# A change to a kernel

A Trainium2 kernel in raw Bass. Each change is traced through the code before it is run; then its result is given, and at the end why.

## The inputs

From the reference program:

~~~python
D_MODEL = 1024
BATCH = 1
SEQ = 256
DEPTH = 2
N_EVEN = (DEPTH + 1) // 2
N_ODD = DEPTH // 2
CHUNK = 64
CONV_K = 4
LN_EPS = 1e-5
NORM_EPS = 1e-6
RET_H = 4
RET_DK = D_MODEL // 8
RET_DV = D_MODEL // 4
ROPE_BASE = 10000.0
ML_H = 4
ML_DK = D_MODEL // 8
ML_DV = D_MODEL // 4
GLA_H = 4
GLA_DK = D_MODEL // 8
GLA_DV = D_MODEL // 4
GLA_RANK = 16
GLA_TAU = 16.0
SSD_HEADDIM = 64
SSD_DINNER = D_MODEL
SSD_H = SSD_DINNER // SSD_HEADDIM
SSD_GROUPS = 4
SSD_HPG = SSD_H // SSD_GROUPS
SSD_N = 128
N_EXPERTS = 16
N_EXPERT_GROUPS = 4
EXPERTS_PER_GROUP = N_EXPERTS // N_EXPERT_GROUPS
TOP_K = 2
GROUP_SCORE_TOPK = 2
D_FF = D_MODEL // 2
DEEPNORM_ALPHA = (2.0 * DEPTH) ** 0.25
DEEPNORM_BETA = (8.0 * DEPTH) ** -0.25
RET_SPLITS = (RET_H * RET_DK, RET_H * RET_DK, RET_H * RET_DV, RET_H * RET_DV)
ML_SPLITS = (ML_H * ML_DK, ML_H * ML_DK, ML_H * ML_DV, ML_H * ML_DV, ML_H, ML_H)
P_AB = sum(RET_SPLITS) + sum(ML_SPLITS)
MIX_AB = RET_H * RET_DV + ML_H * ML_DV
~~~

The reference program's inputs, by name, type and shape:

~~~text
x: float32 [1, 256, 1024]
positions: int32 [1, 256]
w_in_ab: float32 [1, 1024, 6152]
ret_norm_g: float32 [1, 1024]
ml_conv_w: float32 [1, 4, 1024]
ml_conv_b: float32 [1, 1024]
ml_b_i: float32 [1, 4]
ml_b_f: float32 [1, 4]
ml_norm_g: float32 [1, 1024]
w_out_ab: float32 [1, 2048, 1024]
w_in_cd: float32 [1, 1024, 6176]
gla_w_alpha: float32 [1, 16, 512]
gla_b_alpha: float32 [1, 512]
gla_norm_g: float32 [1, 1024]
ssd_conv_w: float32 [1, 4, 2048]
ssd_conv_b: float32 [1, 2048]
ssd_dt_bias: float32 [1, 16]
ssd_a_log: float32 [1, 16]
ssd_d: float32 [1, 16]
ssd_norm_g: float32 [1, 1024]
w_out_cd: float32 [1, 2048, 1024]
w_router: float32 [1024, 16]
b_router: float32 [16]
moe_w_gate: float32 [2, 16, 1024, 512]
moe_w_up: float32 [2, 16, 1024, 512]
moe_w_down: float32 [2, 16, 512, 1024]
ln_mix_g: float32 [2, 1024]
ln_mix_b: float32 [2, 1024]
ln_ffn_g: float32 [2, 1024]
ln_ffn_b: float32 [2, 1024]
~~~

## The kernel

This version passes the check below. Parts that the changes do not touch are left out, as marked.

~~~python
from contextlib import ExitStack
import numpy as np
import concourse.bass as bass
from concourse import mybir
F32 = mybir.dt.float32
I32 = mybir.dt.int32
ALU = mybir.AluOpType
ACT = mybir.ActivationFunctionType
AX = mybir.AxisListType
P = 128
SEQ = 256
TB = SEQ // P
D = 1024
KC = D // P
UNIT = 512
HEADS = 4
# ... lines 17 to 23 left out
SSD_HD = 64
GLA_RANK = 16
MIX = 2048
CAUSAL = SEQ + P
# ... lines 28 to 49 left out
LOG_GAMMA = [float(np.log(1.0 - 2.0 ** (-5.0 - h))) for h in range(HEADS)]
C_ID, C_FREQ, C_CAP = 0, 128, 129
# ... lines 52 to 55 left out
C_ALL = C_RES + P
def shape_constants():
    c = np.zeros((P, C_ALL), np.float32)
    c[:, C_ID:C_ID + P] = np.eye(P)
# ... lines 60 to 84 left out
LAYER_UNITS = len(AB_UNITS) + OUT_UNITS
# ... lines 86 to 88 left out
def build(nc, a, out):
    with ExitStack() as ctx:
        def sb(name, shape, dt=F32):
            return ctx.enter_context(nc.sbuf_tensor(name, shape, dt))
        def sem(name):
            return ctx.enter_context(nc.semaphore(name))
        ctx.enter_context(nc.allow_non_contiguous_dma(reason="a few small parameter loads"))
        bank = [ctx.enter_context(nc.psum_tensor(f"bank{i}", [P, 512], F32)) for i in range(8)]
        ring = sb("ring", [P, RING, KC * UNIT])
        consts = sb("consts", [P, C_ALL])
# ... lines 99 to 101 left out
        tok = sb("tok", [P, 4, TB, D])
# ... lines 103 to 109 left out
        w_alpha = sb("w_alpha", [GLA_RANK, HEADS * DK])
# ... lines 111 to 115 left out
        edge = sb("edge", [P, 2, HEADS])
        hits = sb("hits", [P, TB, 25])
        low = sb("low", [P, TB])
        ml_bias = sb("ml_bias", [HEADS, 2])
# ... lines 120 to 125 left out
        gate_row = spare[0:16, 2 * CAUSAL:2 * CAUSAL + 5 * SEQ].rearrange("p (r n) -> p r n", n=SEQ)
        ones_col = sb("ones_col", [P, 1])
        gate_col = sb("gate_col", [P, 2, TB, 16])
# ... lines 129 to 138 left out
        ones_row = ones_col[0:16, 0:1].to_broadcast([16, SEQ])
        ident = consts[:, C_ID:C_ID + P]
        residual = consts[:, C_RES:C_RES + P]
        cap = consts[:, C_CAP:C_CAP + CAUSAL]
        cmask = consts[:, C_MASK:C_MASK + CAUSAL]
        dist = consts[:, C_DIST:C_DIST + CAUSAL]
        fold = consts[:, C_FOLD:C_FOLD + 2 * EXPERTS]
        zero_row = cap[0:1, 0:P]
# ... lines 147 to 157 left out
        xdt = tok[:, 0, :, :]
# ... lines 159 to 161 left out
        weight_mix = [[by_chunk(x[:, 4 * i:4 * i + 4, :], SEQ) for i in range(2)]
                      for x in (rows_of(tok[:, 2, :, :]), feat[:, 0:8, :])]
        conv_raw = rows_of(tok[:, 3, :, :])
        token_mix = (token_mix, [by_chunk(conv_raw[:, r:r + 2, :], P) for r in (0, 2, 4, 6)])
        dec = yT[:, 0:6, :].rearrange("p a t -> p (a t)").rearrange("p (r n) -> p r n", n=CAUSAL)
        by_head = lambda x: x.rearrange("p a t -> p (a t)").rearrange("p (r n) -> p r n", n=CAUSAL)
        ssd_dec = (spare[:, 0:4 * CAUSAL].rearrange("p (r n) -> p r n", n=CAUSAL), tok[:, 1, :, :].rearrange("p a t -> p (a t)")[:, 0:4 * CAUSAL]
                   .rearrange("p (r n) -> p r n", n=CAUSAL))
        inv_rms = feat[:, 6:8, :]
# ... lines 171 to 176 stand in the diff
        sil = flat(feat[:, 8:10, :])
        hid = flat(feat[:, 10:12, :])
        hid_t = flat(feat[:, 12:14, :]).rearrange("p (k n) -> p k n", n=P)
        ye = feat[:, 14:22, :].rearrange("p (t a) n -> p t (a n)", t=TB)
        selw = feat[:, 22, :].rearrange("p (t n) -> p t n", t=TB)
        selw_t = feat[:, 23, :].rearrange("p (t n) -> p t n", t=TB)
        sel = tok[:, 1, 0, :].rearrange("p (t e n) -> p t e n", t=TB, n=SLOTS)
# ... lines 184 to 199 left out
        early = ((as_unit(yT[:, 0:8, :]), as_unit(yT[:, 8:16, :])), (as_unit(tok[:, 0, :, :]), as_unit(tok[:, 3, :, :])),
                 (spare[:, :].rearrange("p (k n) -> p k n", n=FF), as_unit(tok[:, 2, :, :])))
        EARLY = len(early)
        early_rows = tok[:, 1, 1, :].rearrange("p (k n) -> p k n", n=FF)
        EARLY_IN = 16 * (2 * EARLY + 1)
        lnp = tok[:, 2, :, :]
        ready = [sem(f"bank{i}_ready") for i in range(8)]
        stored = [sem(f"bank{i}_stored") for i in range(8)]
# ... lines 208 to 231 left out
        dec_arg = sem("dec_arg")
# ... lines 233 to 238 left out
        gate_a = sem("gate_a")
# ... lines 240 to 254 left out
        cum_in = sem("cum_in")
        cum_used = sem("cum_used")
        sq_arg = sem("sq_arg")
        sq_ready = sem("sq_ready")
# ... lines 259 to 264 stand in the diff
        first_done = sem("first_done")
        product_done = sem("product_done")
        first_copied = sem("first_copied")
        copied = sem("copied")
# ... lines 269 to 290 left out
            def claim(self, eng, i, b, k):
                if k:
                    eng.wait_ge(self.stored[b], i * MORE_USES[b] + k)
        uses = [0] * 8
        plan = {}
# ... lines 296 to 298 left out
        def job(name, *banks):
            plan[name] = {b: uses[b] for b in banks}
            for b in banks:
                uses[b] += 1
                behind[name, b], fast_uses[b] = fast_uses[b], 0
# ... lines 304 to 345 left out
        for n in range(2):
            pair_job(f"ab{n}")
        job("gate_sum", 4)
        job("gates", 5)
# ... lines 350 to 356 stand in the diff
        for hd in range(2):
            job(f"y_ret{hd}", 6 + hd % 2)
        for hd in range(2, 4):
            job(f"s_ret{hd}", 4 + hd % 2)
        for hd in range(2, 4):
# ... lines 362 to 364 left out
        for hd in range(2):
            job(f"s_ml{hd}", 4 + hd % 2)
        for hd in range(2):
            job(f"y_ml{hd}", 6 + hd % 2)
        for hd in range(2, 4):
            job(f"s_ml{hd}", 4 + hd % 2)
        for hd in range(2, 4):
# ... lines 372 to 386 left out
        for hd in range(2):
            job(f"s_gla{hd}", 4 + hd % 2)
        for hd in range(2):
            job(f"y_gla{hd}", 6 + hd % 2)
        for hd in range(2, 4):
            job(f"s_gla{hd}", 4 + hd % 2)
        for hd in range(2, 4):
# ... lines 394 to 411 left out
        def wait_ready(eng, name, b):
            eng.wait_ge(ready[b], plan[name][b] + 1)
        def wait_stored(eng, name, b):
            eng.wait_ge(stored[b], plan[name][b] + 1)
# ... lines 416 to 420 left out
        def freed(n, half=1):
            layer, u = divmod(n, LAYER_UNITS + MOE_UNITS)
            if u < 12:
                name = ("ab", "cd")[layer] + str(u)
# ... lines 425 to 446 left out
        par_list = [
            (consts[:, C_CAP:], a["consts"][:, C_CAP:]),
            (pos_i, a["positions"].to_broadcast([P, SEQ])),
# ... lines 450 to 460 left out
            (tail_ab[:, :, 0:2 * HEADS], a["w_in_ab"][0, :, AB_TAIL:AB_TAIL + 2 * HEADS].rearrange("(k p) n -> p k n", p=P)),
            (w_router[:, :, :], a["w_router"].rearrange("(p k) n -> p k n", p=P)),
            (b_router[:, :], a["b_router"].rearrange("(o n) -> o n", o=1).to_broadcast([P, EXPERTS])),
# ... lines 464 to 469 left out
        second_list = [
# ... lines 471 to 476 left out
            (ssd_d[:, :], a["ssd_d"].to_broadcast([P, SSD_HEADS])),
        ]
        LATE_UNITS = ("ab8", "ab9", "ab10", "ab11", "cd10", "cd11")
        def unit_of(name):
            return unit_no(("ab", "cd").index(name[:2]), int(name[2:]))
# ... lines 482 to 490 left out
        def place(name, t, c):
            if name in tok_sets:
                i, half = tok_sets[name]
                return tok[:, i, t, half * 512 + c * SEQ:half * 512 + (c + 1) * SEQ]
# ... lines 495 to 504 left out
        def _(sp):
# ... lines 506 to 508 left out
            sp.dma_start(consts[:, 0:C_CAP], a["consts"][:, 0:C_CAP]).then_inc(ident_in, 16)
# ... lines 510 to 519 left out
            for layer, (units, w_out) in enumerate(((AB_UNITS, "w_out_ab"), (CD_UNITS, "w_out_cd"))):
                for u, (name, c0) in enumerate(units):
# ... lines 522 to 534 left out
                n0 = unit_no(layer, LAYER_UNITS)
# ... lines 536 to 540 left out
                def stream_two(n, k, src, half, es=range(2)):
                    for e in es:
                        rows = slice(half * k // 2, (half + 1) * k // 2)
                        if half and n + e == n0 + 6 * EARLY_PAIR + EARLY:
# ... lines 545 to 548 left out
                def stream_part(i, j):
                    src, _, k = pair[j]
                    if i == PAIRS - 1 and j == 4:
                        for c in range(k):
                            for e in range(2):
                                n = n0 + 6 * i + j + e
# ... lines 555 to 559 left out
                    for half in range(2):
                        stream_two(n0 + 6 * i + j, k, src[layer, 2 * i:2 * i + 2], half, es)
                def stream_quarters():
                    n = n0 + 6
# ... lines 564 to 578 left out
                for half in range(2):
                    stream_two(n0, KC, gate[layer, 0:2], half)
# ... lines 581 to 589 left out
                for half in range(2):
                    stream_two(n0 + 2, KC, up[layer, 0:2], half)
                sp.wait_ge(out_used, layer * (OUT_UNITS - 1) + 2)
                fetch_early(0, 0)
                for half in range(2):
                    stream_two(n0 + 4, FF // P, down[layer, 0:2], half)
# ... lines 596 to 607 left out
                with sp.If(load > SLOTS):
                    at = n0 + 6 * (PAIRS - 2)
# ... lines 610 to 613 left out
                    with sp.Fori(0, PASSES - 1) as p:
                        with sp.Fori(0, QUADS) as i:
                            for half in range(2):
                                sp.wait_ge(more.slots, p * PAIRS + i * 2 + (half + 1))
                                for j, (src, e, k) in enumerate(pair):
                                    n = n0 + j
# ... lines 620 to 622 left out
                    for j, (src, e, k) in enumerate(pair):
                        sp.dma_start(slot(n0 + j, k), src[layer, 2 * (PAIRS - 2) + e]) \
                            .then_inc(more.full[(n0 + j) % RING], 16)
# ... lines 626 to 637 left out
        def _(pool):
# ... lines 639 to 641 left out
            for dst, src in par_list[2:PAR_FIRST]:
                pool.dma_start(dst, src).then_inc(rows_in, 16)
            def mix_weights(name):
                unit, w = fast[name], unit_weights(name)
                pool.wait_ge(weights_mixed, 3 * unit + 1)
                nc.gpsimd.tensor_tensor(w[:, 0:4, SEQ:], w[:, 0:4, SEQ:], w[:, 0:4, 0:SEQ], ALU.subtract) \
# ... lines 648 to 653 stand in the diff
                if n == 1:
                    for k in plan["ffn0"]:
                        wait_ready(pool, "ffn0", k)
                elif n == 3:
# ... lines 658 to 660 left out
                else:
                    mix_weights("cd2")
                    pool.wait_ge(gate_ok, 2)
                    pool.dma_start(cum_out, gate_row[0:SSD_HEADS, 3, :]).then_inc(cum_stored, 16)
                    for unit in ("cd3", "cd4", "cd5"):
                        mix_weights(unit)
                    pool.wait_ge(cum_stored, 16)
                    pool.wait_ge(product_done, 5 * fast["cd5"] + 5)
                    for half in range(2):
                        if half:
                            mix_weights("cd10")
                            pool.wait_ge(cum_used, 1)
                        rows = cum_out[half * KC:(half + 1) * KC, :].rearrange("(o h) t -> o (h t)", o=1)
                        pool.dma_start(cum_rows.rearrange("p r n -> p (r n)"), rows.to_broadcast([P, KC * SEQ])) \
                            .then_inc(cum_in, 16)
                    mix_weights("cd11")
                    pool.wait_ge(cum_used, 2)
                pool.dma_start(lnp[:, 0, :], a[g][l:l + 1, :].to_broadcast([P, D])).then_inc(ln_in, 16)
                pool.dma_start(lnp[:, 1, :], a[b][l:l + 1, :].to_broadcast([P, D])).then_inc(ln_in, 16)
# ... lines 680 to 686 left out
        def _(pe):
            def claim(name, b):
                if plan[name][b]:
                    pe.wait_ge(stored[b], plan[name][b])
                units = behind[name, b]
                if units and b in (1, 2):
                    pe.wait_ge(combined, 3 * units - (2 if b == 1 else 0))
                elif units:
                    pe.wait_ge(copied, 3 * (units if (units - 1) % 2 == (b == 3) else units - 1))
            def mm(o, l, r, start=True, stop=True):
                return nc.tensor.matmul(o, l, r, start=start, stop=stop)
            def turn_h(tag):
                for t in range(TB):
                    pe.wait_ge(x_in[t], 16)
                    for j in range(2):
                        for q, b in enumerate(plan[f"{tag}{j}"]):
# ... lines 703 to 718 left out
            def feature_unit(name, n, columns, qs=range(2), lead=None):
                unit_in(n)
                w = ring[:, n % RING, :].rearrange("p (k n) -> p k n", k=KC)
                for q in qs:
                    b = list(plan[name])[q]
                    claim(name, b)
                    for m in (2 * q, 2 * q + 1):
                        for k in range(KC):
# ... lines 727 to 730 left out
                            last = mm(bank[b][:, (m % 2) * SEQ:(m % 2 + 1) * SEQ], columns(w, k, m), hT[:, k, :],
                                      k == 0, k == KC - 1)
                    last.then_inc(ready[b], 1)
            def token_unit(name, n, ts=range(TB), ks=range(KC)):
                unit_in(n)
                w = ring[:, n % RING, :].rearrange("p (k n) -> p k n", k=KC)
                for t in ts:
                    b = list(plan[name])[t]
                    for k in ks:
# ... lines 740 to 743 left out
                        last = mm(bank[b][:, :], hT[:, k, t * P:(t + 1) * P], w[:, k, :], k == 0, k == KC - 1)
# ... lines 745 to 804 left out
            def weights_out(layer, u, t, ks=range(4), halves=range(2), done=False):
# ... lines 806 to 808 left out
                for k in ks:
                    if k == 2 and t == 0:
                        rest_in(n)
                    for half in halves:
# ... lines 813 to 815 left out
                        last = mm(bank[b][:, :], yT[:, 4 * u + k, t * P:(t + 1) * P],
# ... lines 817 to 822 left out
            def y_turn(layer, n):
# ... lines 824 to 828 left out
                src = tok[:, 1 if n < 2 else 3, :, :]
                for q, b in enumerate(plan[name]):
# ... lines 831 to 837 left out
            def values(name, b, n_prob, v, start_cols=0, width=DV, n_heads=1, den=None, tell=True, slots=None):
                for t in range(TB):
                    for j in range(t + 1):
                        lhs = slots[:, t * P:(t + 1) * P] if j == 0 else slots[:, SEQ:SEQ + P]
                        last = mm(bank[b][:, t * DV + start_cols:t * DV + start_cols + width], lhs, v(j),
                                  j == 0, j == t)
                return last
            def score_group(b, kk, qq, parts, start=True, stop=True):
                for j in range(2):
                    last = mm(bank[b][:, j * SEQ:j * SEQ + SEQ - j * P], kk[parts, j * P:(j + 1) * P],
# ... lines 848 to 850 left out
            def keep_busy(b, count):
                for _ in range(count):
                    mm(bank[b][:, 0:SEQ], w_logit[:, 0:4, :].rearrange("p k n -> p (k n)"),
# ... lines 854 to 861 left out
            for (src, n_rows), b in zip(((rows_ab, ROWS_AB["n"]), (rows_cd, ROWS_CD["n"])), plan["params"]):
                claim("params", b)
                nc.tensor.transpose(bank[b][:, 0:n_rows], src[:, :], consts[0:n_rows, C_ID:C_ID + n_rows]) \
# ... lines 865 to 867 left out
            def column_groups(name, w):
                b = first_of(name)
                claim(name, b)
                for q in range(2):
                    for j in range(4):
                        last = mm(bank[b][SLOTS * j:SLOTS * (j + 1), 0:SEQ], w[:, 4 * q + j, :], hT[:, 4 * q + j, :],
                                  q == 0, q == 1)
                last.then_inc(ready[b], 1)
            def fold_groups(name, of, count):
# ... lines 877 to 879 left out
                for q in range(2):
                    last = mm(bank[b][0:count, q * SEQ:(q + 1) * SEQ], fold[:, q * count:(q + 1) * count], sums4)
                last.then_inc(ready[b], 1)
            column_groups("gate_sum", tail_ab)
            def gate_turns():
                b0 = first_of("gate_cols")
                claim("gate_cols", b0)
                pe.wait_ge(gate_ok, 1)
                for q, row in enumerate((2, 4)):
                    for t in range(TB):
                        last = nc.tensor.transpose(bank[b0][:, (q * TB + t) * 16:(q * TB + t) * 16 + HEADS],
# ... lines 891 to 903 stand in the diff
                pe.wait_ge(fix_in, 1)
                mm(bank[b0][:, 0:4 * EXPERTS], all_ones, route[:, 4:6, :, :].rearrange("p a t e -> p (a t e)")) \
                    .then_inc(ready[b0], 1)
            def s_ret(hd):
# ... lines 908 to 911 left out
                for j in range(2):
                    for c in range(2):
                        last = mm(bank[b][:, j * SEQ:j * SEQ + SEQ - j * P],
# ... lines 915 to 917 left out
            def y_ret(hd):
# ... lines 919 to 923 left out
                values("", b, 0, lambda j: tok[:, 0, j, hd * DV:(hd + 1) * DV],
# ... lines 925 to 931 left out
            def y_ml(hd):
# ... lines 933 to 938 left out
                for t in range(TB):
                    for j in range(t + 1):
                        mm(bank[bd][:, 400 + t:401 + t],
                           slots[:, t * P:(t + 1) * P] if j == 0 else slots[:, SEQ:SEQ + P], ones_col[:, :],
                           j == 0, j == t)
                values("", b, 0, lambda j: tok[:, 2, j, hd * DV:(hd + 1) * DV], slots=slots) \
                    .then_inc(ready[b], 1)
            first_product("ab2", unit_no(0, 2))
            fold_groups("gates", "gate_sum", HEADS)
# ... lines 948 to 990 left out
            def turn_z(layer, t):
                for half in range(2):
                    wait_stored(pe, f"mix{layer}", 2 * t + half)
                for q, b in enumerate(plan[f"turn{layer}{t}"]):
# ... lines 995 to 998 left out
            def router(layer, t):
                claim(f"router{layer}{t}", 6)
                pe.wait_ge(fix_ready, layer + 1)
                for q, b in enumerate(plan[f"turn{layer}{t}"]):
                    wait_stored(pe, f"turn{layer}{t}", b)
                    for j in range(4):
                        last = mm(bank[6][SLOTS * j:SLOTS * (j + 1), 0:P], w_logit[:, 4 * q + j, :],
                                  zT[t][:, 4 * q + j, :], q == 0, q == 1)
                last.then_inc(ready[6], 1)
            def logits(layer, t):
                claim(f"logits{layer}{t}", 7)
                wait_stored(pe, f"router{layer}{t}", 6)
                mm(bank[7][:, 0:EXPERTS], stage[t], fold[:, 0:EXPERTS]).then_inc(ready[7], 1)
            def ranks(layer, t):
                claim(f"rank{layer}{t}", 6)
                pe.wait_ge(rank_in, TB * layer + t + 1)
                mm(bank[6][:, 0:EXPERTS], cmask[:, 0:P], route[:, 2, t, :])
                mm(bank[6][:, EXPERTS:2 * EXPERTS], all_ones, route[:, 2, t, :]).then_inc(ready[6], 1)
            def pull(layer, half, t, j):
# ... lines 1018 to 1023 left out
                for c in range(2):
                    last = mm(bank[b][:, c * SEQ:(c + 1) * SEQ], h[:, t, 2 * j + c:D:KC],
# ... lines 1026 to 1067 left out
            def dense_pair(b, rows, wt, chunks, cols=slice(0, FF), mid=None):
                for k in range(chunks):
                    for e in range(2):
                        last = mm(bank[b][e * 2 * SLOTS:(e + 1) * 2 * SLOTS, :], rows(k, e), wt[e](k)[:, cols],
# ... lines 1072 to 1086 left out
            def experts(layer):
                n0 = unit_no(layer, LAYER_UNITS)
# ... lines 1089 to 1095 left out
                def weights(pair, j, k):
# ... lines 1097 to 1099 left out
                    n = n0 + 6 * pair + j
# ... lines 1101 to 1111 left out
                def by_halves(b, k, wt, cols):
                    for z in range(TB):
                        for e in range(2):
                            g = 2 * z + e
                            last = mm(bank[b][SLOTS * g:SLOTS * (g + 1), :],
# ... lines 1117 to 1252 left out
            def more_experts(layer, it, i):
                w = mores[layer]
                n0 = unit_no(layer, LAYER_UNITS)
# ... lines 1256 to 1298 left out
            def overflow(layer, pending, load):
                more = mores[layer]
                n0 = unit_no(layer, LAYER_UNITS)
                with pe.If(load > SLOTS):
# ... lines 1303 to 1312 left out
                    for j in range(6):
                        pe.wait_ge(more.full[(n0 + j) % RING], 16 * ((PASSES - 1) * PAIRS + 1))
# ... lines 1315 to 1367 left out
            def y_gla(hd):
# ... lines 1369 to 1373 left out
                values("", b, 0, lambda j: tok[:, 0, j, hd * DV:(hd + 1) * DV],
# ... lines 1375 to 1412 left out
            def y_ssd(g):
# ... lines 1414 to 1419 left out
                for c in range(2):
                    if c == 0:
                        pe.wait_ge(prob_ready, HEADS + g + 1)
# ... lines 1423 to 1433 left out
            def sq_ssd(g):
# ... lines 1435 to 1437 left out
                for c in range(2):
                    last = mm(bank[b][:, 0:SEQ], all_ones, yT[:, KC + 2 * g + c, :], c == 0, c == 1)
# ... lines 1440 to 1481 left out
        def _(act):
            steps = [0]
            roots = [0]
            def step(ins):
                ins.then_inc(act_step, 1)
                steps[0] += 1
# ... lines 1488 to 1498 left out
            def token_unit(name, f, ts=range(TB)):
                i, half = tok_sets[name]
                for t in ts:
                    b = list(plan[name])[t]
                    wait_ready(act, name, b)
                    fn(tok[:, i, t, half * 512:(half + 1) * 512], bank[b][:, :], f).then_inc(stored[b], 1)
# ... lines 1505 to 1513 left out
            def activate(name, f):
                i, half = tok_sets[name]
                for t in range(TB):
                    wait_unit(act, name, t)
                    x = tok[:, i, t, half * 512:(half + 1) * 512]
# ... lines 1519 to 1526 left out
            def conv_end(first, ms, n_done):
                for i, m in enumerate(ms):
                    act.wait_ge(conv_sum, n_done + i + 1)
                    fn(feat[:, first + m, :], feat[:, first + m, :], ACT.Silu).then_inc(conv_done, 1)
            def root(e, src, t=None):
# ... lines 1532 to 1536 left out
                step(fn(rstd[:, r], src[:, r], ACT.Ln, bias=eps[:, e:e + 1]))
                settle()
                fn(rstd[:, r], rstd[:, r], ACT.Exp, scale=-0.5).then_inc(rstd_ready, 1)
            def y_turns(layer, cols, parts):
                for n in parts:
                    b = list(plan[f"yturn{layer}_{n}"])[1]
                    wait_ready(act, f"yturn{layer}_{n}", b)
                    for k in range(2):
                        c = 4 * n + 2 + k
                        ins = fn(yT[:, c, :], bank[b][:, k * SEQ:(k + 1) * SEQ], ACT.Copy, scale=cols[:, c:c + 1])
                        step(ins) if k == 0 else ins.then_inc(stored[b], 1)
# ... lines 1548 to 1569 left out
            act.wait_ge(gate_a, 1)
            step(fn(gate_row[0:HEADS, 1, :], gate_row[0:HEADS, 1, :], ACT.Exp, scale=-1.0))
            settle()
            fn(gate_row[0:HEADS, 1, :], gate_row[0:HEADS, 1, :], ACT.Ln, bias=1.0).then_inc(gate_b, 1)
            sum_copy("ab2", 0, 1)
            first_copy("ab3")
            act.wait_ge(gate_a, 2)
            fn(gate_row[0:HEADS, 4, :], gate_row[0:HEADS, 4, :], ACT.Exp, scale=-1.0).then_inc(gate_ok, 1)
            sum_copy("ab2", 2)
            act.wait_ge(rot_ready, 4)
            for hd in range(HEADS):
                if hd == 2:
                    sum_copy("ab3", 0)
                fn(dec[:, hd, :], dist, ACT.Exp, scale=LOG_GAMMA[hd]).then_inc(dec_done, 1)
            sum_copy("ab3", 1)
# ... lines 1585 to 1593 stand in the diff
                fn(mlexp[:, hd, :], mlexp[:, hd, :], ACT.Exp).then_inc(dec_done, 1)
            sum_copy("ab4", 2)
            sum_copy("ab5", 0)
            activate("ab4", ACT.Silu)
# ... lines 1598 to 1738 left out
            act.wait_ge(gate_a, 3)
            step(fn(gate_row[0:16, 2, :], gate_row[0:16, 1, :], ACT.Exp, scale=-1.0))
            settle()
            step(fn(gate_row[0:16, 2, :], gate_row[0:16, 2, :], ACT.Ln, bias=1.0))
            fn(ssd_par[:, 1:2], ssd_par[:, 1:2], ACT.Exp).then_inc(gate_b, 1)
            sum_copy("cd2", 0)
            act.wait_ge(gate_a, 4)
            step(fn(flat(gtmp), flat(gtmp), ACT.Exp, scale=-1.0))
# ... lines 1747 to 1753 stand in the diff
                fn(k_far[:, hd % 2, :], bcum[:, hd, 0:P], ACT.Exp, scale=-1.0 / GLA_TAU,
                   bias=edge[:, 0, hd:hd + 1]).then_inc(kexp, 1)
            def gla_blocks(hd):
                if hd:
                    wait_ready(act, f"s_gla{hd - 1}", first_of(f"s_gla{hd - 1}"))
                for i in range(SEQ // GLA_BLOCK):
                    s, k = i // 4 * P, 8 * hd + i
                    fn(k_blocks[:, i, :], bcum[:, hd, s:s + P], ACT.Exp, scale=-1.0 / GLA_TAU,
                       bias=gate_col[:, 0, :, :].rearrange("p a b -> p (a b)")[:, k:k + 1]).then_inc(kexp, 1)
            sum_copy("cd2", 1)
            first_copy("cd3")
            act.wait_ge(gate_a, 5)
# ... lines 1766 to 1789 left out
            root(1, mv[:, :, 1])
            root(1, mv[:, :, 1])
            conv_unit("cd6", 8, cols_cd, ROWS_CD["conv_w"] + 48, ROWS_CD["conv_b"], 0, 8)
            conv_unit("cd7", 12, cols_cd, ROWS_CD["conv_w"] + 48, ROWS_CD["conv_b"], 4, 12)
# ... lines 1794 to 1800 stand in the diff
                    act.wait_ge(combined, 3 * fast[name] + (2 if c else 3))
                    act.wait_ge(copied, 3 * fast[name] + 3)
                    rows = flat(z_rows[:, first + 2 * c:first + 2 * c + 2, :])
                    fn(rows, rows, ACT.Silu).then_inc(activated, 1)
# ... lines 1805 to 1844 left out
        def _(dve):
# ... lines 1846 to 1849 left out
            def step(ins):
                ins.then_inc(dve_step, 1)
                steps[0] += 1
            def settle():
                dve.wait_ge(dve_step, steps[0])
            def link(ins):
                step(ins)
# ... lines 1857 to 1864 left out
            step(V.memset(ones_col[:, :], 1.0))
            step(V.memset(gate_col[:, :, :, :], 0.0))
            step(V.memset(eps[:, 0:1], LN_EPS))
            step(V.memset(eps[:, 1:2], NORM_EPS))
            step(V.memset(tail_ab[:, :, 2 * HEADS:], 0.0))
            step(V.memset(hits[:, :, :], 0.0))
            step(V.memset(w_logit[:, :, :], 0.0))
# ... lines 1872 to 1875 left out
            link(V.tensor_scalar(angle, pos_f, consts[:, C_FREQ:C_FREQ + 1], None, ALU.mult))
            for q, shift in enumerate((0.25, 0.0)):
# ... lines 1878 to 1894 left out
            step(V.tensor_scalar(trig[:, 1, 0:SEQ], trig[:, 0, SEQ:512], -1.0, None, ALU.mult))
# ... lines 1896 to 1905 left out
            def mix_weights(name):
                unit, w, sums = fast[name], unit_weights(name), mixes(name)
                n = unit_of(name)
                dve.wait_ge(ring_full[n % RING], landed(n))
                dve.wait_ge(ring_rest[n % RING], landed(n))
                if unit:
                    dve.wait_ge(product_done, 5 * unit - 2)
                V.tensor_tensor(sums[1], w[:, 4:8, SEQ:], w[:, 0:4, SEQ:], ALU.subtract).then_inc(weights_mixed, 1)
                dve.wait_ge(weights_mixed, 3 * unit + 1)
                V.tensor_tensor(sums[0], sums[1], w[:, 0:4, 0:SEQ], ALU.add).then_inc(weights_mixed, 1)
# ... lines 1916 to 1930 left out
            def rotate(name, first, between=None):
                for q, b in enumerate(plan[name]):
# ... lines 1933 to 1935 left out
                    even = bank[b][:, 0:SEQ].rearrange("p (o t) -> p o t", o=1).to_broadcast([P, 2, SEQ])
                    odd = bank[b][:, SEQ:512].rearrange("p (o t) -> p o t", o=1).to_broadcast([P, 2, SEQ])
# ... lines 1938 to 1940 left out
                    step(V.tensor_tensor(two(rot[:, 0, :]), even, two(trig[:, 0, :]), ALU.mult))
# ... lines 1942 to 1954 left out
            rotate("ab1", 4, lambda: mix_weights("ab2"))
# ... lines 1956 to 1960 left out
            G = gate_row[0:HEADS, :, :]
            link(V.tensor_scalar(G[:, 0, :], bank[b0][0:HEADS, SEQ:512], ml_bias[:, 1:2], None, ALU.add))
            V.tensor_scalar(G[:, 2, :], bank[b0][0:HEADS, 0:SEQ], ml_bias[:, 0:1], None, ALU.add) \
                .then_inc(stored[b0], 1)
            V.scalar_tensor_tensor(out=G[:, 1, :], in0=G[:, 0, :], scalar=-1.0, in1=G[:, 0, :], op0=ALU.mult,
                                   op1=ALU.max).then_inc(gate_a, 1)
# ... lines 1967 to 1969 left out
            link(V.tensor_tensor_scan(G[:, 1, :], ones_row[0:HEADS, :], G[:, 0, :], 0.0, ALU.mult, ALU.add))
            link(V.tensor_tensor(G[:, 2, :], G[:, 2, :], G[:, 1, :], ALU.subtract))
            link(V.tensor_tensor_scan(G[:, 3, :], ones_row[0:HEADS, :], G[:, 2, :], 0.0, ALU.mult, ALU.max))
            link(V.tensor_tensor(G[:, 4, :], G[:, 1, :], G[:, 3, :], ALU.add))
            V.tensor_scalar(G[:, 3, :], G[:, 3, :], -1.0, None, ALU.mult).then_inc(gate_a, 1)
            for n in (2, 3):
                blend(f"ab{n}", 0)
                mix_last(f"ab{n}")
                blend(f"ab{n}", 1)
                mix_weights(f"ab{n + 1}")
                blend(f"ab{n}", 2)
            b0 = first_of("gate_cols")
            wait_ready(dve, "gate_cols", b0)
            V.tensor_copy(gate_col[:, :, :, 0:HEADS],
                          bank[b0][:, 0:64].rearrange("p (q t n) -> p q t n", q=2, t=TB)[:, :, :, 0:HEADS]) \
                .then_inc(stored[b0], 1)
            wait_stored(dve, "gate_cols", b0)
            def logit_weights(layer):
                wide = lambda x: x.rearrange("p (k o) -> p k o", o=1).to_broadcast([P, KC, EXPERTS])
# ... lines 1989 to 1991 left out
                link(V.tensor_tensor(scratch, w_router[:, :, :], wide(ln_cols[:, layer, 0, :]), ALU.mult))
                return V.tensor_reduce(route[:, 4 + layer, 0, :], scratch.rearrange("p k e -> p e k"), AX.X, ALU.add)
            def scaled_router(layer):
# ... lines 1995 to 2024 stand in the diff
            mix_weights("ab5")
            blend("ab4", 2)
            link(logit_weights(0))
# ... lines 2028 to 2034 left out
            def head_stats(src):
                for t in range(TB):
                    step(V.bn_stats(stat[:, t, :], src(t)))
                settle()
                step(V.bn_aggr(mv[:, 0, :], stat[:, 0, :]))
# ... lines 2040 to 2052 left out
            def y_ret(hd):
# ... lines 2054 to 2059 left out
                for t in range(TB):
                    ins = V.scalar_tensor_tensor(out=tok[:, 1, t, cols], in0=bank[b][:, t * DV:(t + 1) * DV],
                                                 scalar=mv[:, t, 0:1], in1=tok[:, 1, t, cols],
                                                 op0=ALU.subtract, op1=ALU.mult)
                    ins.then_inc(stored[b], 1) if t else step(ins)
                wait_stored(dve, f"y_ret{hd}", b)
                for t in range(TB):
                    ins = V.tensor_scalar(tok[:, 1, t, cols], tok[:, 1, t, cols], rstd[:, t:t + 1], None, ALU.mult)
# ... lines 2068 to 2074 left out
            mix_weights("ab6")
# ... lines 2076 to 2080 left out
            mix_weights("ab7")
# ... lines 2082 to 2086 left out
            def raw_taps(first, raw0, ms, n_done):
                for i, m in enumerate(ms):
# ... lines 2089 to 2109 left out
            mix_weights("ab8")
# ... lines 2111 to 2117 left out
            mix_weights("ab9")
# ... lines 2119 to 2124 left out
            mix_weights("ab10")
            blend("ab9", 2)
            def y_turns(layer, cols, parts):
                for n in parts:
                    b = list(plan[f"yturn{layer}_{n}"])[0]
                    wait_ready(dve, f"yturn{layer}_{n}", b)
                    for k in range(2):
# ... lines 2132 to 2134 left out
                        step(ins) if k == 0 else ins.then_inc(stored[b], 1)
            y_turns(0, cols_ab, (0, 1))
            def p_ml(hd):
                b = first_of(f"s_ml{hd}")
                decayed(f"s_ml{hd}", b, hd, QK_SCALE, mlexp[:, hd, :], 4 + hd + 1).then_inc(prob_ready, 1)
            def den_ml(hd):
# ... lines 2141 to 2146 left out
                link(V.tensor_tensor(den, den, gate_col[:, 1, :, hd], ALU.max))
                link(V.reciprocal(den, den))
            def y_ml(hd):
# ... lines 2150 to 2152 left out
                for t in range(TB):
                    ins = V.scalar_tensor_tensor(out=tok[:, 3, t, cols], in0=bank[b][:, t * DV:(t + 1) * DV],
                                                 scalar=ml_den[:, hd % 2, t:t + 1], in1=tok[:, 3, t, cols],
                                                 op0=ALU.mult, op1=ALU.mult)
                    ins.then_inc(stored[b], 1) if t else step(ins)
                wait_stored(dve, f"y_ml{hd}", b)
                head_stats(lambda t: tok[:, 3, t, cols])
                wait_root()
                for t in range(TB):
                    ins = V.tensor_scalar(tok[:, 3, t, cols], tok[:, 3, t, cols], mv[:, t, 0:1], rstd[:, t:t + 1],
# ... lines 2163 to 2168 left out
            mix_weights("ab11")
# ... lines 2170 to 2186 left out
            def sum_half(name, t, half, b):
# ... lines 2188 to 2192 left out
                step(V.bn_stats(stat[:, 2 * t + half, :], h[:, t, cols]))
# ... lines 2194 to 2215 left out
            def routing(layer, t):
# ... lines 2217 to 2229 left out
                two = lambda x: x.rearrange("p g (i o) -> p g i o", o=1).to_broadcast([P, GROUPS, 2, 2])
                two_r = lambda x: x.rearrange("p g (o i) -> p g o i", o=1).to_broadcast([P, GROUPS, 2, 2])
                across = lambda x: six(x)[:, :, 1:5].rearrange("p g (a b) -> p g a b", a=2)
                step(V.tensor_tensor(across(sums6[t]), two(member(sel_in)[:, :, 0, :]), two_r(member(sel_in)[:, :, 1, :]),
# ... lines 2234 to 2363 left out
            def ffn_stats(layer, t, qs=range(2)):
                for q in qs:
                    wait_ready(dve, f"ffn{layer}", 4 + 2 * t + q)
                    step(V.bn_stats(stat[:, 2 * t + q, :], bank[4 + 2 * t + q][:, :]))
# ... lines 2368 to 2406 left out
            for u, first in ((0, 0), (1, 4)):
                if u:
                    gained()
                    dve.wait_ge(h_ready, 2 * TB)
                    mix_weights("cd2")
                for q, b in enumerate(plan[f"cd{u}"]):
# ... lines 2413 to 2416 left out
            step(V.tensor_copy(ssd_dc[0:SSD_HD, :], ssd_d[0:SSD_HD, 0::2]))
            step(V.tensor_copy(ssd_dc[SSD_HD:, :], ssd_d[SSD_HD:, 1::2]))
            G = gate_row[0:16, :, :]
            wait_ready(dve, "alpha_in", 5)
            step(V.tensor_copy(G[:, 0, :], bank[5][0:16, 0:SEQ]))
            V.tensor_scalar(G[:, 4, :], bank[5][0:16, SEQ:], ssd_par[:, 0:1], None, ALU.add).then_inc(stored[5], 1)
            wait_stored(dve, "alpha_in", 5)
            V.scalar_tensor_tensor(out=G[:, 1, :], in0=G[:, 4, :], scalar=-1.0, in1=G[:, 4, :], op0=ALU.mult,
                                   op1=ALU.max).then_inc(gate_a, 1)
# ... lines 2426 to 2432 left out
            for q, b in enumerate(plan["alpha"]):
                wait_ready(dve, "alpha", b)
                for hd in (2 * q, 2 * q + 1):
# ... lines 2436 to 2438 left out
                    ins.then_inc(stored[b], 1) if hd % 2 else step(ins)
                wait_stored(dve, "alpha", b)
            V.scalar_tensor_tensor(out=gtmp, in0=bcum, scalar=-1.0, in1=bcum, op0=ALU.mult, op1=ALU.max).then_inc(gate_a, 1)
# ... lines 2442 to 2445 left out
            for hd in range(HEADS):
                link(V.tensor_tensor_scan(bcum[:, hd, :], dec[:, 0, 0:SEQ], gtmp[:, hd, :], 0.0, ALU.mult, ALU.add))
                if hd == 1:
                    blend("cd2", 1)
                    mix_weights("cd3")
            refs = gate_col[:, 0, :, :].rearrange("p a b -> p (a b)").rearrange("p (h i) -> p h i", h=HEADS)
            step(V.tensor_scalar(edge[:, 0, :], bcum[:, :, P - 1], 1.0 / GLA_TAU, None, ALU.mult))
            step(V.tensor_scalar(edge[:, 1, :], bcum[:, :, P - 1], -1.0 / GLA_TAU, None, ALU.mult))
            V.tensor_scalar(refs, bcum[:, :, GLA_MID::GLA_BLOCK], 1.0 / GLA_TAU, None, ALU.mult) \
                .then_inc(gate_a, 1)
            blend("cd2", 2)
            dve.wait_ge(gate_a, 5)
            def dt_columns():
                b0 = first_of("dt_cols")
                wait_ready(dve, "dt_cols", b0)
                link(V.tensor_copy(gate_col[:, 1, :, :], bank[b0][:, 0:32].rearrange("p (t n) -> p t n", t=TB)))
                V.tensor_scalar(route[:, 5, :, :], bank[b0][:, 32:64].rearrange("p (t n) -> p t n", t=TB), -1.0,
                                None, ALU.mult).then_inc(stored[b0], 1)
            def gla_head(hd, meanwhile):
                blocks = lambda x: x.rearrange("p (i c) -> p i c", c=GLA_BLOCK)
                V.tensor_tensor(blocks(dec[:, hd, 0:SEQ]), blocks(bcum[:, hd, :]),
                                bcum[:, hd, GLA_MID::GLA_BLOCK].rearrange("p (i o) -> p i o", o=1)
                                .to_broadcast([P, SEQ // GLA_BLOCK, GLA_BLOCK]), ALU.subtract).then_inc(dec_arg, 1)
                meanwhile()
                dve.wait_ge(kexp, 10 * hd + 1)
                step(V.tensor_tensor(dec[:, hd, SEQ:], dec[:, hd, SEQ:], feat[:, hd, P:], ALU.mult))
# ... lines 2472 to 2474 left out
                step(V.scalar_tensor_tensor(out=feat[:, hd, :], in0=dec[:, hd, 0:SEQ], scalar=GLA_CAP,
# ... lines 2476 to 2493 left out
            def y_gla(hd):
# ... lines 2495 to 2500 left out
                for t in range(TB):
                    ins = V.scalar_tensor_tensor(out=tok[:, 1, t, cols], in0=bank[b][:, t * DV:(t + 1) * DV],
                                                 scalar=rstd[:, t:t + 1], in1=tok[:, 1, t, cols],
                                                 op0=ALU.mult, op1=ALU.mult)
                    ins.then_inc(stored[b], 1) if t else step(ins)
# ... lines 2506 to 2510 left out
            mix_weights("cd4")
# ... lines 2512 to 2516 left out
            mix_weights("cd5")
# ... lines 2518 to 2530 left out
            mix_weights("cd10")
            taps("cd7", 12, cols_cd, cw, 16, 4, 12)
            y_turns(1, cols_cd, (0, 1))
            def xs_by_dt():
                heads = lambda x: x.rearrange("p (n d) -> p n d", d=SSD_HD)
                nh = 4 * P // SSD_HD
                wide = lambda x: x.rearrange("p (n o) -> p n o", o=1).to_broadcast([P, nh, SSD_HD])
                for n in range(4):
# ... lines 2539 to 2541 left out
                    V.tensor_tensor(heads(xdt[:, t, c0 * P:(c0 + 4) * P]), heads(bank[b][:, :]),
                                    wide(gate_col[:, 1, t, h0:h0 + nh]), ALU.mult).then_inc(stored[b], 1)
            def ssd_args(g):
                dve.wait_ge(cum_in, 16 * (g // 2 + 1))
                for r in range(4):
                    for j in range(2):
                        ins = V.scalar_tensor_tensor(
                            out=ssd_dec[g % 2][:, r, j * SEQ:j * SEQ + SEQ - j * P],
                            in0=cum_rows[:, 4 * (g % 2) + r, j * P:SEQ], scalar=route[:, 5, j, 4 * g + r:4 * g + r + 1],
                            in1=cap[:, j * SEQ:j * SEQ + SEQ - j * P], op0=ALU.add, op1=ALU.min)
# ... lines 2552 to 2558 stand in the diff
                wait_ready(dve, f"s_ssd{g}", b)
                for r in range(4):
                    dve.wait_ge(dec_done, 12 + 4 * g + r + 1)
# ... lines 2562 to 2565 left out
            def ssd_gate(g):
                b = first_of(f"y_ssd{g}")
                wait_ready(dve, f"y_ssd{g}", b)
                for c in range(2):
# ... lines 2570 to 2572 left out
                    step(ins) if c == 0 else ins.then_inc(stored[b], 1)
# ... lines 2574 to 2598 left out
            mix_weights("cd11")
# ... lines 2600 to 2640 left out
def kernel(**inputs):
# ... lines 2642 to 2645 left out
    for name in _INS + ["consts"]:
        v = np.ascontiguousarray(shape_constants() if name == "consts" else inputs[name])
        arrays[f"in_{name}"] = v
        aps[name] = nc.dram_tensor(f"in_{name}", v.shape, mybir.dt.from_np(v.dtype), kind="ExternalInput").ap()
    out = nc.dram_tensor("out_0", (1, SEQ, D), F32, kind="ExternalOutput").ap()
# ... lines 2651 to 2653 left out
~~~

## The check

Each version is built for the chip and then run in the instruction-level simulator with its race detector on. The run must end, and the outputs must be finite and agree with the reference within bounds. A version can fail by a data race, a semaphore race, a deadlock, NaN or inf, wrong values, a read of memory that it has not written, or a refusal by the build. The simulator fills memory that was never written with NaN and refuses most reads of bytes that still belong to an earlier tile.

## Change 1, to the kernel above

~~~diff
--- before.py
+++ after.py
@@ -171,6 +171,8 @@
         cum_rows = tok[:, 2, :, :].rearrange("p a t -> p (a t)").rearrange("p (r n) -> p r n", n=SEQ)
         z_rows = yT[:, 8:16, :]
         cum_out = nc.dram_tensor("cum_out", (SSD_HEADS, SEQ), F32, kind="Internal").ap()
+        ml_out = nc.dram_tensor("ml_out", (HEADS, SEQ), F32, kind="Internal").ap()
+        ml_rows = tok[:, 3, 0, :].rearrange("p (r n) -> p r n", n=SEQ)
         mlexp = feat[:, 16:22, :].rearrange("p a t -> p (a t)").rearrange("p (r n) -> p r n", n=CAUSAL)
         flat = lambda x: x.rearrange("p a t -> p (a t)")
         xg = (feat[:, 0:8, :], hT)
@@ -259,6 +261,8 @@
         rms_ready = sem("rms_ready")
         y_cols = sem("y_cols")
         fix_ready = sem("fix_ready")
+        ml_stored = sem("ml_stored")
+        ml_in = sem("ml_in")
         tokens_mixed = sem("tokens_mixed")
         weights_mixed = sem("weights_mixed")
         pool_mixed = sem("pool_mixed")
@@ -350,7 +354,6 @@
         for n in range(2, 12):
             fast_job(f"ab{n}")
         job("gate_cols", 4)
-        job("gate_rows", 6, 7)
         for hd in range(2):
             job(f"s_ret{hd}", 4 + hd % 2)
         job("fix", 5)
@@ -648,6 +651,11 @@
                     .then_inc(pool_mixed, 1)
             for n in range(2, 12):
                 mix_weights(f"ab{n}")
+            pool.wait_ge(gate_a, 2)
+            pool.dma_start(ml_out, gate_row[0:HEADS, 3, :]).then_inc(ml_stored, 16)
+            pool.wait_ge(ml_stored, 16)
+            pool.dma_start(ml_rows.rearrange("p r n -> p (r n)"),
+                           ml_out.rearrange("(o h) t -> o (h t)", o=1).to_broadcast([P, HEADS * SEQ])).then_inc(ml_in, 16)
             lns = [("ln_mix_g", "ln_mix_b", 0), ("ln_ffn_g", "ln_ffn_b", 0),
                    ("ln_mix_g", "ln_mix_b", 1), ("ln_ffn_g", "ln_ffn_b", 1)]
             for n, (g, b, l) in enumerate(lns):
@@ -891,13 +899,6 @@
                                                    gate_row[0:HEADS, row, t * P:(t + 1) * P],
                                                    consts[0:HEADS, C_ID:C_ID + HEADS])
                 last.then_inc(ready[b0], 1)
-                for q, b in enumerate(plan["gate_rows"]):
-                    claim("gate_rows", b)
-                    for hd in (2 * q, 2 * q + 1):
-                        last = mm(bank[b][:, (hd % 2) * SEQ:(hd % 2 + 1) * SEQ],
-                                  consts[0:HEADS, C_ID + hd:C_ID + hd + 1].to_broadcast([HEADS, P]),
-                                  gate_row[0:HEADS, 3, :])
-                    last.then_inc(ready[b], 1)
             def router_fix():
                 b0 = first_of("fix")
                 claim("fix", b0)
@@ -1585,9 +1586,8 @@
             first_copy("ab4")
             sum_copy("ab3", 2)
             sum_copy("ab4", 0)
-            for b in plan["gate_rows"]:
-                wait_stored(act, "gate_rows", b)
             for hd in range(HEADS):
+                act.wait_ge(dec_arg, hd + 1)
                 if hd == 2:
                     sum_copy("ab4", 1)
                     first_copy("ab5")
@@ -1747,7 +1747,7 @@
             settle()
             fn(flat(gtmp), flat(gtmp), ACT.Ln, bias=1.0).then_inc(gate_b, 1)
             def gla_head(hd):
-                act.wait_ge(dec_arg, hd + 1)
+                act.wait_ge(dec_arg, HEADS + hd + 1)
                 fn(dec[:, hd, 0:SEQ], dec[:, hd, 0:SEQ], ACT.Exp, scale=1.0 / GLA_TAU).then_inc(dec_done, 1)
                 fn(dec[:, hd, SEQ:], bcum[:, hd, P:], ACT.Exp, scale=1.0 / GLA_TAU,
                    bias=edge[:, 1, hd:hd + 1]).then_inc(kexp, 1)
@@ -1794,7 +1794,7 @@
             y_turns(1, cols_cd, (0, 1))
             def ssd_exps(g):
                 for r in range(4):
-                    act.wait_ge(dec_arg, HEADS + 4 * g + r + 1)
+                    act.wait_ge(dec_arg, 2 * HEADS + 4 * g + r + 1)
                     fn(ssd_dec[g % 2][:, r, :], ssd_dec[g % 2][:, r, :], ACT.Exp).then_inc(dec_done, 1)
             def z_unit(name, first):
                 for c in (1, 0):
@@ -1995,30 +1995,15 @@
                 V.tensor_tensor(w_logit[:, :, 0:EXPERTS], w_router[:, :, :],
                                 ln_cols[:, layer, 0, :].rearrange("p (k o) -> p k o", o=1)
                                 .to_broadcast([P, KC, EXPERTS]), ALU.mult).then_inc(fix_ready, 1)
-            def decay_args(name, heads, buf, n0):
-                for q, b in enumerate(plan[name]):
-                    wait_ready(dve, name, b)
-                    for r in (2 * q, 2 * q + 1):
-                        for j in range(2):
-                            ins = V.scalar_tensor_tensor(
-                                out=buf(r)[:, j * SEQ:j * SEQ + SEQ - j * P],
-                                in0=bank[b][:, (r % 2) * SEQ + j * P:(r % 2 + 1) * SEQ],
-                                scalar=heads(r, j), in1=cap[:, j * SEQ:j * SEQ + SEQ - j * P],
-                                op0=ALU.add, op1=ALU.min)
-                            if j == 0:
-                                step(ins)
-                            else:
-                                ins.then_inc(stored[b] if r % 2 else dec_arg, 1)
-            for q, b in enumerate(plan["gate_rows"]):
-                wait_ready(dve, "gate_rows", b)
-                for r in (2 * q, 2 * q + 1):
-                    for j in range(2):
-                        ins = (V.scalar_tensor_tensor(
-                            out=mlexp[:, r, j * SEQ:j * SEQ + SEQ - j * P],
-                            in0=bank[b][:, (r % 2) * SEQ + j * P:(r % 2 + 1) * SEQ],
-                            scalar=gate_col[:, 0, j, r:r + 1], in1=cap[:, j * SEQ:j * SEQ + SEQ - j * P],
-                            op0=ALU.add, op1=ALU.min))
-                        step(ins) if not (r % 2 and j) else ins.then_inc(stored[b], 1)
+            dve.wait_ge(ml_in, 16)
+            for r in range(HEADS):
+                for j in range(2):
+                    ins = V.scalar_tensor_tensor(
+                        out=mlexp[:, r, j * SEQ:j * SEQ + SEQ - j * P], in0=ml_rows[:, r, j * P:SEQ],
+                        scalar=gate_col[:, 0, j, r:r + 1], in1=cap[:, j * SEQ:j * SEQ + SEQ - j * P],
+                        op0=ALU.add, op1=ALU.min)
+                    if j:
+                        ins.then_inc(dec_arg, 1)
             blend("ab4", 0)
             mix_last("ab4")
             blend("ab4", 1)
@@ -2552,7 +2537,7 @@
                         if j:
                             ins.then_inc(dec_arg, 1)
                 if g % 2:
-                    dve.wait_ge(dec_arg, HEADS + 4 * g + 4)
+                    dve.wait_ge(dec_arg, 2 * HEADS + 4 * g + 4)
                     V.tensor_copy(low[:, 0:1], ones_col[:, :]).then_inc(cum_used, 1)
             def ssd_probs(g):
                 b = first_of(f"s_ssd{g}")
~~~

### Trace

1. The diff, hunk by hunk.
 - Views: a DRAM tensor `ml_out` [4, 256] and `ml_rows`, a view of `tok[:, 3, 0, :]` as [P, 4, 256].
 - Semaphores: `ml_stored` and `ml_in` are added.
 - Plan: `job("gate_rows", 6, 7)` goes, so one use fewer of banks 6 and 7.
 - Pool: after the `ab` mixing loop, wait `gate_a` 2, DMA row 3 of `gate_row` to `ml_out`, wait, then broadcast DMA to `ml_rows`.
 - PE: the row broadcast matmuls of `gate_rows` go.
 - ACT: the `stored` waits become `dec_arg` waits, 1 to 4. The GLA thresholds rise by 4 and the SSD ones from HEADS to 2 * HEADS.
 - DVE: `decay_args` and the PSUM loop go. `dve.wait_ge(ml_in, 16)` and a loop reading `ml_rows` come in. The `g % 2` wait rises by 4.

2. Shapes of the two DMAs. `gate_row[0:HEADS, 3, :]` is [4, 256], and so is `ml_out`. The second source is "(o h) t -> o (h t)" with o = 1, giving [1, 1024], broadcast to [128, 1024]. The destination `tok[:, 3, 0, :]` has 1024 fp32 per partition. Sizes agree. Both are plain fp32 copies issued from GpSimd, which the DMA page allows. The second waits for `ml_stored` 16, the full increment, so the DRAM read-after-write is ordered.

3. Plan counters. `job` gives every job on banks 6 and 7 its number from `uses[b]`, and `claim`, `wait_ready` and `wait_stored` all take it from `plan`. Removing one job shifts all of them together. PE made one `ready` increment per bank in the removed block, and DVE made one `stored` increment per bank in its removed loop (at r = 1 and r = 3, j = 1). Both sides go with the waits in ACT and DVE. No printed line still names `plan["gate_rows"]`.

4. `dec_arg` counts. The new loop increments only at j = 1: r = 0 gives 1, r = 1 gives 2, r = 3 gives 4. `gla_head` adds one per head, 5 to 8, matching `HEADS + hd + 1`. SSD adds 4 per group: g = 0 gives 9 to 12, matching `2 * HEADS + 4 * g + r + 1`. For g = 3 the last is 24, and the DVE wait `2 * HEADS + 4 * g + 4` is 24. These agree. At j = 0 no increment is attached, but the j = 1 instruction follows it on the same in-order DVE, and ACT waits only for the later one. Whether completion of j = 1 covers j = 0 to the race detector would rest on the in-order DVE queue; `ssd_args` shows the same `if j:` shape, though that alone does not prove it. This is minor beside what follows.

5. New operands. The `scalar_tensor_tensor` reads `ml_rows` in SBUF, `cap` in SBUF and a [P, 1] scalar from `gate_col`, all starting at partition 0. For j = 0 the widths are 256, 256, 256; for j = 1 the output is `[SEQ:SEQ + 128]`, the input `[128:256]` and the cap `[256:384]`, each 128 wide. The operands are legal, and no quadrant mismatch arises.

6. Who produces `ml_in`, and when does Pool reach it? The Pool stream reads:
 `for n in range(2, 12): mix_weights(f"ab{n}")`
 `pool.wait_ge(gate_a, 2)`
 and only then the two DMAs. The loop body is one line, and the new lines stand at the level of the `for`. So Pool has to finish the mixing of ab2 through ab11 before issuing either DMA.
 Each Pool `mix_weights` starts, after its definitions, with `pool.wait_ge(weights_mixed, 3 * unit + 1)`, where `unit = fast[name]`. `fast_job` is called for `range(2, 12)`, so ab2 is unit 0, ab3 is 1, ab4 is 2 and ab5 is 3. Thresholds are 1, 4, 7 and 10, and 28 for ab11 (unit 9).

7. Who raises `weights_mixed`? The DVE's `mix_weights` does, once on `sums[1]` and once on `sums[0]`, and the DVE also waits for `3 * unit + 1` between them. The third increment of a unit is presumably in `mix_last`, whose body is left out. DVE order before the new wait:
 - `rotate("ab1", 4, lambda: mix_weights("ab2"))` mixes unit 0;
 - the loop `for n in (2, 3)` does `mix_last("ab2")`, `mix_weights("ab3")`, `mix_last("ab3")`, `mix_weights("ab4")`;
 - the `gate_cols` copy;
 - `dve.wait_ge(ml_in, 16)`.
 Increments so far: 3 for ab2, 3 for ab3, 2 for ab4, hence 8. If the left-out third increment sat elsewhere, three started units still give at most 9.

8. Which DVE line supplies the tenth? `mix_weights("ab5")` stands after `blend("ab4", 0)`, `mix_last("ab4")` and `blend("ab4", 1)`, and all of these follow the new wait in the DVE program. The DVE queue is strict FIFO, and a stalled wait holds everything behind it.
 Trip by trip on Pool: ab2 passes at 1, ab3 passes at 4, ab4 passes at 7, ab5 needs 10 and sees 8. Pool stops there. The `ml_in` DMA is behind it, behind ab6 to ab11 as well.

9. Could another engine raise either semaphore? `ml_in` is created by this change, and its only increment is the Pool broadcast. For `weights_mixed`, a threshold of 3 * unit + 1 marks the first sum of that unit, which the printed DVE line computes. Any other engine reaching 10 before that sum would break the meaning of the DVE's own wait between its two sums. So the cycle is: DVE waits for `ml_in`, Pool's DMA waits behind `mix_weights("ab5")`, and that waits for DVE's `mix_weights("ab5")`, behind the `ml_in` wait.
 Does the old code have it? Its DVE waited at that place for PE's `ready`, fed by `gate_ok` and not by Pool's mixing of ab5, so no such edge existed.

10. Remaining places. `gate_row` row 3 receives its negation with `gate_a` 2, so the awaited value does cover the source. The bytes of `tok[:, 3, 0, :]` also serve as `conv_raw` and as the ab gate values; the ACT writers before this point and the layer 0 token mix views are partly left out, so an overlap cannot be settled. It would matter only if the DMA were ever issued. The ACT waits on `dec_arg` 1 also hang, as a consequence.

11. Weighing. The thresholds, shapes and operands hold. The cycle between DVE and Pool is present on every schedule, since both sides are program order on one engine plus a semaphore. It comes before any use of `ml_rows`, so a wrong overlap there would not be met first. The forecast is a run in which DVE stands at `ml_in` and Pool at `weights_mixed` 10, and the simulator stops with a deadlock.

Verdict before the run: it deadlocks (chance of passing: 2 in 100).

### Result

The version deadlocked.

~~~text
DeadlockException: Deadlock detected!
simulate(): machine quiescent with 22 timeline(s) still parked — deadlock:
  core 0 I-1111: parked on SemWait { wait: SyncWait { sync_type: semaphore, id: 195, ant_name: Some("copied"), wait_mode: sem_ge_imm, wait_value: Some(8), wait_reg: None }, receive_overhead_ns: 12 }
  core 0 I-4934: parked on SemWait { wait: SyncWait { sync_type: semaphore, id: 157, ant_name: Some("dec_arg"), wait_mode: sem_ge_imm, wait_value: Some(1), wait_reg: None }, receive_overhead_ns: 8 }
  core 0 I-6031: parked on SemWait { wait: SyncWait { sync_type: semaphore, id: 188, ant_name: Some("ml_in"), wait_mode: sem_ge_imm, wait_value: Some(16), wait_reg: None }, receive_overhead_ns: 7 }
[cut]
~~~

## Trying a fix

Steps 6 to 8 found this cycle: I-6031, parked on `ml_in` 16, matches the DVE wait, while the broadcast stands behind Pool's `mix_weights("ab5")`. I-4934 on `dec_arg` 1 follows from it. The repair issues both DMAs after ab4. The message is cut; `copied` 8 is likely downstream.

~~~diff
--- before.py
+++ after.py
@@ -650,5 +650,5 @@
                 nc.gpsimd.tensor_tensor(w[:, 0:4, SEQ:], w[:, 0:4, SEQ:], w[:, 0:4, 0:SEQ], ALU.subtract) \
                     .then_inc(pool_mixed, 1)
-            for n in range(2, 12):
+            for n in range(2, 5):
                 mix_weights(f"ab{n}")
             pool.wait_ge(gate_a, 2)
@@ -657,4 +657,6 @@
             pool.dma_start(ml_rows.rearrange("p r n -> p (r n)"),
                            ml_out.rearrange("(o h) t -> o (h t)", o=1).to_broadcast([P, HEADS * SEQ])).then_inc(ml_in, 16)
+            for n in range(5, 12):
+                mix_weights(f"ab{n}")
             lns = [("ln_mix_g", "ln_mix_b", 0), ("ln_ffn_g", "ln_ffn_b", 0),
                    ("ln_mix_g", "ln_mix_b", 1), ("ln_ffn_g", "ln_ffn_b", 1)]
~~~

From DVE, Pool now needs only `weights_mixed` 7 and `gate_a` 2 before the DMAs, and DVE raises both ahead of its `ml_in` wait. Pool then mixes ab5 to ab11 in the old order, so no count changes. The open risk is `tok[:, 3, 0, :]`: a left-out view or an early writer may share those bytes, which the deadlock would have hidden. The `dec_arg` counts agree, so a pass is likelier than not. Chance of passing: 80 in 100.

The patched version passed the check.

The run confirms that issuing both DMAs after ab4 ends the cycle, and that the simulator found no fault in `tok[:, 3, 0, :]`; it was not run on a chip. The patch cures the fault and keeps the whole change. It gives up no order that the change could have kept: DVE's first sum of ab5 stands behind its `ml_in` wait, so Pool could not have mixed ab5 before the DMAs. The link of `copied` 8 to the cycle was a guess.

## Why change 1 failed

The deciding rule comes from the code: a producer must not stand behind a wait that its consumer satisfies only later. The queues of VectorE and GpSimd are strict FIFO and engines meet only at semaphores, as the Trainium skill's PSUM and overview pages state, so a chip should hang too (not run). Before the change, DVE waited at this place for PE's `ready` on banks 6 and 7, and, since that kernel passed, that wait did not depend on Pool's mixing of ab5.

The trace in hindsight. The forecast was right, by the real cause. The printed part of the message shows the DVE's wait but not Pool's; Pool's side rests on the code and on the pass of the patch. Steps 6 to 8 decided it, and they hold. Step 7 guesses that the third increment sits in `mix_last`, whose body is left out, but its bound of 9 decides the case either way. Step 9's "fed by `gate_ok` and not by Pool" rests partly on left-out PE lines; only the absence of an edge to Pool's ab5 matters, and the passing kernel bears that out. The patched version keeps the `dec_arg` counts, the operands and the `ml_rows` view, so the doubts of steps 4 and 10 are settled for the simulator only.

To carry over. When a DMA is added to an engine's stream and another engine waits for it, list every earlier wait in the issuing stream and check that each is met by increments that do not themselves stand behind the consumer's new wait.
